# A change to a kernel

A Trainium2 kernel in raw Bass. Each change is traced through the code before it is run; then its result is given, and at the end why.

## The inputs

From the reference program:

~~~python
D_MODEL = 1024
BATCH = 1
SEQ = 256
DEPTH = 2
EPS = 1e-6
GLA_HEADS = 4
GLA_DK = 128
GLA_DV = 256
GLA_GATE_RANK = 16
GLA_GATE_TAU = 16.0
GLA_CHUNK = 64
GLA_PROJ = GLA_HEADS * (2 * GLA_DK + 2 * GLA_DV) + GLA_GATE_RANK
SWA_HEADS = 16
SWA_KV_HEADS = 4
SWA_GROUP = SWA_HEADS // SWA_KV_HEADS
SWA_HEAD_DIM = 64
SWA_WINDOW = 128
SWA_BLOCK = 128
ROT_DIM = SWA_HEAD_DIM // 4
ROPE_THETA = 500000.0
PEER_HEADS = 8
PEER_N_KEYS = 128
PEER_EXPERTS = PEER_N_KEYS * PEER_N_KEYS
PEER_TOPK = 16
PEER_QDIM = 256
PEER_BLOCK = 128
CHUNK = 64
Q_BLOCK = 128
D_FF = 4 * D_MODEL
A_HEADS = 4
A_DQK = 128
A_DV = D_MODEL // A_HEADS
B_HEADS = 8
B_NOPE = 128
B_ROPE = 64
B_VDIM = D_MODEL // B_HEADS
B_QLORA = 384
B_KVLORA = 256
ROPE_THETA_2 = 10000.0
N_A = DEPTH // 2
N_B = DEPTH - N_A
A_PROJ = A_HEADS * (2 * A_DQK + A_DV) + D_MODEL + 2 * A_HEADS
_drawn_inputs = setup_inputs
def setup_inputs(seed=0):
    out = dict(first_inputs(seed))
    for name, value in second_inputs(seed + 1).items():
        if name != "x":
            out[name + "_2"] = value
    return out
def setup_inputs(seed=0):
    import zlib
    import numpy as np
    out = dict(_drawn_inputs(seed))
    spreads = {}
    factors = {'norm_g': 3.314,
     'gla_b_g2': 4.359,
     'gla_norm_g': 7.062,
     'kv_mod_b': 6.407,
     'kv_norm_g': 8.0,
     'swa_sinks': 8.0,
     'mod_b_2': 2.682,
     'norm_g_2': 3.094,
     'a_head_norm_2': 8.0,
     'b_q_norm_2': 8.0,
     'kv_mod_b_2': 8.0,
     'kv_norm_2': 8.0,
     'kv_lora_norm_2': 8.0}
    for name, (base, spread) in spreads.items():
        noise = np.random.default_rng([zlib.crc32(name.encode()), seed]).standard_normal(out[name].shape)
        drawn = base * np.exp(spread * noise) if base else spread * noise
        out[name] = __import__('jax').numpy.asarray(drawn.astype(out[name].dtype))
    for name, factor in factors.items():
        out[name] = (out[name] * factor).astype(out[name].dtype)
    return out
~~~

## The kernel

This version passes the check below. Parts that the changes do not touch are left out, as marked.

~~~python
from contextlib import ExitStack
import numpy as np
import concourse.bass as bass
from concourse import mybir
from concourse.alu_op_type import AluOpType as ALU
ACT = mybir.ActivationFunctionType
AX = mybir.AxisListType.X
F32 = mybir.dt.float32
I32 = mybir.dt.int32
U32 = mybir.dt.uint32
F32R = mybir.dt.float32r
BF16 = mybir.dt.bfloat16
P = 128
D = 1024
DC = D // P
SEQ = 256
# ... lines 17 to 19 left out
RING = 2
# ... lines 21 to 24 left out
CHUNK = 64
SWA_H, SWA_KV, SWA_D = 16, 4, 64
# ... lines 27 to 29 left out
LORA_Q, LORA_KV, NOPE, ROPE, MLA_H = 384, 256, 128, 64, 8
FF = 4096
# ... lines 32 to 39 left out
START = {}
# ... lines 41 to 43 left out
    START[_name] = N_SLABS
# ... lines 45 to 50 left out
TILES = 128
TILE0 = {}
# ... lines 53 to 55 left out
        TILE0[_name] = _at
        _at += 2 * _n
STRIPS = 28
FIRST_STRIPS = 6
LOOP_STRIPS = 6
MOD1 = [0, 6]
# ... lines 62 to 64 left out
SH1, SC1, G1, SH2, SC2, G2 = range(6)
V_STRIPS = [[6, 7, 8, 12, 13, 9], [14, 15, 16, 17, 18, 22]]
SIDE_STRIPS = {"swa": [10, 11], "ml": [19, 20, 21, 26, 27], "mla": [23, 24, 25]}
ORDER = (list(range(FIRST_STRIPS)) + V_STRIPS[0] + SIDE_STRIPS["swa"] + V_STRIPS[1] + SIDE_STRIPS["ml"]
         + SIDE_STRIPS["mla"])
assert sorted(ORDER) == list(range(STRIPS))
PLACE = [ORDER.index(n) for n in range(STRIPS)]
# ... lines 72 to 74 left out
N_COLS = 0
# ... lines 76 to 91 left out
def build(nc, io, marks):
    new_marks = {}
    with ExitStack() as ctx:
        def sb(name, shape, dt=F32):
            return ctx.enter_context(nc.sbuf_tensor(name, shape, dt))
        def sem(name):
# ... lines 98 to 106 stand in the diff
        cols = sb("cols", [P, N_COLS])
        rows = sb("rows", [P, N_ROWS_KEPT])
        subk = sb("subk", [P, 2, 2, KEYS])
        w_gates = sb("w_gates", [P, DC, 8])
        modc = sb("modc", [P, STRIPS, 8])
        c_act = sb("c_act", [P, 16])
        scale_c = sb("scale_c", [P, 8])
# ... lines 114 to 116 left out
        zeros = sb("zeros", [P, P])
        iota = sb("iota", [P, P])
        band = sb("band", [P, 2 * P])
        after = sb("after", [P, 2 * P])
# ... lines 121 to 124 left out
        ps = ctx.enter_context(nc.psum_tensor("ps", [P, 8, BANK], F32))
# ... lines 126 to 128 left out
        split_hi = sb("split_hi", [P, 2, D], F32R)
        split_lo = sb("split_lo", [P, 2, D], F32R)
        with ExitStack() as scope:
# ... lines 132 to 139 stand in the diff
        gate_lo = sb("gate_lo", [P, 2, SEQ], F32R)
# ... lines 141 to 160 left out
        yT = common.take(DC, SEQ)
        LAYER = common.at
        kept = gate[:, LAYER:LAYER + NT * D].rearrange("p (a b) -> p a b", a=NT)
        vector_steps, scalar_steps, tensor_steps, gpsimd_steps = (
# ... lines 165 to 177 stand in the diff
        first_mod_used = sem("first_mod_used")
        mod_landed = [sem("mod_landed0"), sem("mod_landed1")]
        mod_used = sem("mod_used")
        strip_added = sem("strip_added")
        strip_summed = sem("strip_summed")
        strip_stored = sem("strip_stored")
        u_drained, u_copied, u_added = sem("u_drained"), sem("u_copied"), sem("u_added")
        hot_rows, hot_cols = sem("hot_rows"), sem("hot_cols")
        hot_equal = sem("hot_equal")
        mlp_drained, mlp_squared, hid_made = sem("mlp_drained"), sem("mlp_squared"), sem("hid_made")
        hid_hi_made = sem("hid_hi_made")
        routes_full = sem("routes_full")
        out_written = sem("out_written")
# ... lines 191 to 193 left out
            def step(self, mark=None):
                self.n += 1
                if mark:
                    new_marks[mark] = (self.key, self.n)
                return 1
            def wait_ge(self, semaphore, value):
                if self.seen.get(id(semaphore), 0) < value:
                    self.seen[id(semaphore)] = value
                    self.eng.wait_ge(semaphore, value)
        def when(mark):
            key, value = marks.get(mark, ("V", 1))
            return sems[key], value
# ... lines 206 to 217 left out
        ang = G0.take(NT, 40)
# ... lines 219 to 234 stand in the diff
        def first_mod_loads(eng, strips):
            for s in strips:
                for k in range(DC):
                    if s:
                        eng.wait_ge(first_mod_used, (s - 1) * DC + k + 1)
                    eng.dma_start(first_mod[:, k, :], io["mod"][s * DC + k]).then_inc(first_mod_landed[s >= 2][k], 16)
        def first_mod_vector(v, strips):
            v.wait_ge(*when("c_act"))
            for s in strips:
                acc = first_acc[:, s % 2, :]
                if s >= 2:
                    v.wait_ge(*when(f"first_strip{s - 2}.sum"))
                for k in range(DC):
                    v.eng.wait_ge(first_mod_landed[s >= 2][k], 16 * (s + 1 - 2 * (s >= 2)))
                    w = first_mod[:, k, :]
                    if k == 0:
                        ins = nc.vector.tensor_scalar(acc, w, c_act[:, 0:1], None, ALU.mult)
                    else:
                        v.eng.wait_ge(first_mod_used, s * DC + k)
                        ins = nc.vector.scalar_tensor_tensor(out=acc, in0=w, scalar=c_act[:, k:k + 1], in1=acc,
                                                             op0=ALU.mult, op1=ALU.add)
                    ins.then_inc(first_mod_used, 1)
        def first_mod_store(v, strips, bank):
            v.wait_ge(*when(f"first_strip{strips[1]}.sum"))
            for n, s in enumerate(strips):
                nc.vector.tensor_tensor(modc[:, s, :], ps_reg(bank, 8 * n, 8),
                                        cols[:, COLS["mod_b"] + 8 * s:COLS["mod_b"] + 8 * s + 8], ALU.add) \
                    .then_inc(vector_steps, v.step(f"first_strip{s}"))
        def strip_sum_tensor(acc, bank, at=0):
# ... lines 264 to 267 left out
        def first_mod_tensor(t, strips, bank):
            for mark in free[bank]:
                t.wait_ge(*when(mark))
            for n, s in enumerate(strips):
                t.eng.wait_ge(first_mod_used, (s + 1) * DC)
                strip_sum_tensor(first_acc[:, s % 2, :], bank, 8 * n) \
                    .then_inc(tensor_steps, t.step(f"first_strip{s}.sum"))
            free[bank] = [f"first_strip{strips[1]}"]
# ... lines 276 to 374 left out
        def stats_scalar(a, name, after, src=None, n=D, parts=NT):
# ... lines 376 to 390 left out
        def std_scalar(a, name, parts=NT):
            a.wait_ge(*when(f"{name}.var"))
            nc.scalar.activation(stat[:, 32:32 + parts], stat[:, 16:16 + parts], ACT.Sqrt) \
                .then_inc(scalar_steps, a.step(f"{name}.std"))
        def norm_scalar(a, name, after):
            stats_scalar(a, name, after)
            std_scalar(a, name)
            a.wait_ge(*when(f"{name}.rstd"))
# ... lines 399 to 407 stand in the diff
            turned_vector(v, name, hT, lambda c: scale_c[:, c:c + 1], lambda c: modc[:, PLACE[sh], c:c + 1])
        def turn_tensor(t, name, src, ready, bank=0, chunks=DC):
            for c in range(chunks):
                b = bank + c // 2
                if c % 2 == 0:
                    for mark in free[b]:
                        t.wait_ge(*when(mark))
                for i in range(NT):
                    for mark in ready(i, c):
# ... lines 417 to 422 left out
        def turned_vector(v, name, dst, mul=None, add=None, bank=0, chunks=DC, out=None):
            for c in range(chunks):
                v.wait_ge(*when(f"{name}.turned{c // 2}"))
                src = ps[:, bank + c // 2, (c % 2) * SEQ:(c % 2 + 1) * SEQ]
                if mul is None:
                    ins = nc.vector.tensor_copy(dst[:, c, :], src)
                elif add is None:
                    ins = nc.vector.tensor_scalar(dst[:, c, :], src, mul(c), None, ALU.mult)
                else:
                    ins = nc.vector.tensor_scalar(dst[:, c, :], src, mul(c), add(c), ALU.mult, ALU.add)
                ins.then_inc(vector_steps, v.step(f"{out or name}.T{c}"))
# ... lines 434 to 439 left out
        def gemm_T(t, name, weights, blocks, chunks, src, ready, bank=0, nbanks=4):
            per = min(blocks, 4 if chunks == 3 else SLAB // (chunks * P))
            for b in range(blocks):
                s = START[weights] + b // per
                w = slab(t, s) if b % per == 0 else ring[:, s % RING, :]
                bk = bank + (b // 2) % nbanks
# ... lines 446 to 460 left out
        def gemm_M(t, name, weights, chunks, per, width, src, ready, bank=0):
# ... lines 462 to 485 left out
        def residual_vector(v, name, ready, bank=0, scale=None, returned=0):
# ... lines 487 to 662 left out
        def gla_scalar(a):
            for g in range(4):
                a.wait_ge(*when(f"gla_qk.full{g}"))
                dst = (q if g < 2 else k)[:, 2 * (g % 2):2 * (g % 2) + 2, :].rearrange("p a b -> p (a b)")
# ... lines 667 to 695 left out
            for i in range(NT):
                for g in range(2):
                    bk = 2 * i + g
# ... lines 699 to 706 left out
        def gla_vector(v):
# ... lines 708 to 760 left out
            for n in range(NCH - 1):
                bk = 4 + 2 * (n % 2)
# ... lines 763 to 824 left out
        assert B.at <= 4224
# ... lines 826 to 839 stand in the diff
            ins.then_inc(lo_free, 1)
        def parts_sum_vector(dst, bank):
            src = ps[:, bank:bank + 2, :].rearrange("p a (q n) -> p a n q", q=2)
            return nc.vector.tensor_reduce(dst.rearrange("p (a n) -> p a n", a=2), src, AX, ALU.add)
        def split_gemm_T(t, name, weights, blocks, parts):
            for b in range(blocks):
                tile = TILE0[weights] + b
                bk = b % 4
# ... lines 848 to 857 stand in the diff
        def peer_score_tensor(t, l):
            split_gemm_T(t, f"pq{l}", f"peer_q{l}", 2 * PEER_H, h_parts)
            for i in range(NT):
                for g in range(2 * PEER_H):
                    bk = 4 + (4 * i + g // 4) % 4
# ... lines 863 to 868 left out
                    if g % 4 == 3:
                        ins.then_inc(tensor_steps, t.step(f"sc{l}.full{i}{g // 4}"))
# ... lines 871 to 875 left out
            def u_slab(i, j):
                t.eng.wait_ge(u_drained, i * 8 + (l * 68 + j + 1))
                for e in range(2):
                    tile = first_tile + 2 * j + e
                    out = ps[:, j % 4, e * SEQ:(e + 1) * SEQ]
                    t.eng.wait_ge(hi_made, i * 16 + (tile + 1))
                    for part in (hT_hi, hT_lo):
# ... lines 883 to 889 stand in the diff
                        if c == 0:
                            ins.then_inc(hi_free, 1)
                    ins.then_inc(lo_free, 1)
            with t.eng.Fori(0, 3) as i:
# ... lines 894 to 900 left out
            def routed(i):
                for j in range(8):
                    routes_group_tensor(t, i * 8 + (2 * l * GROUPS + j - GROUPS), j % 2)
                    t.eng.wait_ge(u_added, i * 8 + (l * 32 + j - 31))
                    if j == 1:
                        t.eng.wait_ge(u_drained, l * 68 + 36)
# ... lines 907 to 913 stand in the diff
            t.seen.clear()
# ... lines 915 to 917 left out
        def split_hi_scalar(a, name, i, j, e, per=4):
            tile = TILE0[name] + 2 * j + e
            s = START[name] + j
            slot = s % RING
            if name in ("v0", "v1"):
                a.eng.wait_ge(lo_free, i * (2 * per) + (tile + 1))
                nc.scalar.activation(gate_hi[:, e, :], at(gate, i, 2 * per * SEQ, (2 * j + e) * SEQ, SEQ), ACT.Copy)
# ... lines 925 to 941 stand in the diff
            v.eng.wait_ge(hi_made, i * 16 + (tile + 1))
            v.eng.wait_ge(lo_free, i * 16 + (tile + 1))
            if name in ("v0", "v1"):
# ... lines 945 to 951 stand in the diff
            a.wait_ge(x_kept, 16 * (l + 1))
            for c in range(DC):
                a.wait_ge(*when(f"n2_{l}.T{c}"))
                nc.scalar.activation(hT_hi[:, c, :], hT[:, c, :], ACT.Copy) \
                    .then_inc(scalar_steps, a.step(f"pq{l}.hi{c}"))
            for g in range(8):
                for e in range(2):
                    if g < 7:
                        split_hi_scalar(a, f"peer_q{l}", 0, g + 1, e)
            for i in range(NT):
                for g in range(4):
                    a.wait_ge(*when(f"sc{l}.full{i}{g}"))
                    nc.scalar.activation(scores[:, i, 4 * g:4 * g + 4, :].rearrange("p a b -> p (a b)"),
                                         ps[:, 4 + g, :], ACT.Copy).then_inc(scalar_steps, a.step(f"sc{l}.out{i}{g}"))
            for j in range(4):
                nc.scalar.activation(stat[:, 60 + j:61 + j], zeros[:, 0:1], ACT.Copy).then_inc(u_drained, 1)
            def drain(i, j):
                a.eng.wait_ge(lo_free, i * 16 + (TILE0[f"u{l}"] + 2 * j + 4))
# ... lines 970 to 990 left out
            def step(i, first=False):
                for j in range(8):
                    for e in range(2):
                        split_hi_scalar(a, f"u{l}", i, j, e, 8)
                    if j:
                        drain(i, j - 1)
                    elif not first:
                        drain(i - 1, 7)
                    if j == 4 and isinstance(i, int) and i == 3:
                        a.wait_ge(*when(f"chosen{l}"))
                        w = e_sel[:, 2, :, :].rearrange("p a b -> p (a b)")
                        nc.scalar.activation(w, w, ACT.Exp).then_inc(scalar_steps, a.step(f"weights{l}.exp"))
# ... lines 1003 to 1022 left out
            nc.vector.max_index(idx[:, 8:16], vals[:, 8:16], left).then_inc(vector_steps, v.step())
        def peer_choose_vector(v, l):
            for c in range(DC):
                v.wait_ge(*when(f"pq{l}.hi{c}"))
                nc.vector.tensor_tensor(hT_lo[:, c, :], hT[:, c, :], hT_hi[:, c, :].bitcast(F32), ALU.subtract) \
                    .then_inc(vector_steps, v.step(f"pq{l}.lo{c}"))
            for g in range(8):
                v.wait_ge(*when(f"pq{l}.full{g}"))
                parts_sum_vector(peer_qT[:, 2 * g:2 * g + 2, :].rearrange("p a b -> p (a b)"), 2 * (g % 2)) \
                    .then_inc(vector_steps, v.step(f"pq{l}.out{g}"))
            for i in range(NT):
                for g in range(4):
                    v.wait_ge(*when(f"sc{l}.out{i}{g}"))
# ... lines 1036 to 1140 left out
        def routes_merge_vector(v, p, i, j):
            v.eng.wait_ge(routes_full, i * 8 + (p * GROUPS + j + 1))
            gv = gate[:, :].rearrange("p (n t) -> p n t", t=SEQ)[:, (p % 2) * HALF:(p % 2 + 1) * HALF, :]
            if isinstance(i, int):
                dst = gv[:, :, 64 * i + 8 * j:64 * i + 8 * j + 8]
            else:
                dst = gv[:, :, bass.ds(i * 64 + 8 * j, 8)]
            nc.vector.tensor_tensor(dst, dst, ps[:, 5 + j % 2, :].rearrange("p (t n) -> p n t", t=8),
                                    ALU.mult).then_inc(banks_free, 1)
        STRIP_CHUNKS = [[0], [1], [2], [3, 4], [5], [6], [7], []]
        def routed_slab_vector(v, name, l, i, j, first, with_strip=False):
            odd = name[0] == "v"
# ... lines 1153 to 1159 stand in the diff
                v.eng.wait_ge(u_drained, (l + 1) * 68 if odd else l * 68 + 4 + 32)
            if not odd and not (first and j == 0):
# ... lines 1162 to 1164 left out
            elif not first:
# ... lines 1166 to 1168 left out
        def u_sum_vector(v, l, i, j):
# ... lines 1170 to 1172 left out
            nc.vector.tensor_tensor(u, u, ps[:, bank:bank + 2, SEQ:2 * SEQ], ALU.add).then_inc(u_added, 1)
# ... lines 1174 to 1204 left out
        def routes_group_tensor(t, n_group, r):
# ... lines 1206 to 1208 left out
            for n in range(8):
                for m in range(W_PARTS):
                    ins = nc.tensor.matmul(ps[:, 5 + r % 2, n * HALF:(n + 1) * HALF], hot_c[r % 2][:, n, :],
# ... lines 1212 to 1228 stand in the diff
                        tile = first_tile + 2 * j + e
                        t.eng.wait_ge(hi_made, i * 16 + (tile + 1))
                        for w, g in ((split_hi, gate_hi), (split_hi, gate_lo), (split_lo, gate_hi)):
# ... lines 1232 to 1238 stand in the diff
                                                           w[:, e, nb * BANK:(nb + 1) * BANK],
                                                           start=False, stop=True, skip_group_check=True)
                                    if n == 0 and nb == 0 and w is split_lo:
                                        ins.then_inc(hi_free, 1)
                        ins.then_inc(lo_free, 1)
# ... lines 1244 to 1290 left out
        def copy_scalar(a, name, dsts, bank, func=ACT.Copy, width=BANK):
# ... lines 1292 to 1318 left out
        def scores_tensor(t, at_, products, ready):
            for mark in ready:
                t.wait_ge(*when(mark))
            for i in range(NT):
                for g in range(at_.groups[i]):
                    bk = at_.bank["s", i, g]
# ... lines 1325 to 1334 left out
        def values_tensor(t, at_, values):
            nm = at_.name
            for i in range(NT):
                for g in range(at_.groups[i]):
                    bk = at_.bank["t", i, g]
# ... lines 1340 to 1349 left out
                for b in range(2):
                    bk = at_.bank["o", i, b]
# ... lines 1352 to 1362 left out
        def softmax_vector(v, at_, dst, scale, mask, sinks=None):
# ... lines 1364 to 1503 left out
        def post_scalar(a, name, bank=0):
# ... lines 1505 to 1511 left out
        def post_vector(v, name, gain, g, row_bank, bank=0):
# ... lines 1513 to 1701 left out
        MLP_STEPS = FF // P // 8
        def mlp_tensor(t, l):
# ... lines 1704 to 1707 left out
            for c in range(DC):
                t.wait_ge(*when(f"m2_{l}.hi{c}"))
                t.wait_ge(*when(f"m2_{l}.lo{c}"))
            with t.eng.Fori(0, MLP_STEPS) as i:
                for j in range(4):
                    t.eng.wait_ge(mlp_drained, i * 4 + (l * 20 + j + 3))
# ... lines 1714 to 1720 stand in the diff
                    t.wait_ge(*when(mark))
# ... lines 1722 to 1724 left out
            def step(i, first):
                for j in range(4):
                    t.eng.wait_ge(hid_made, i * 4 + (l * 16 + j + 1))
                    for e in range(2):
                        tile = TILE0[f"ffn2_{l}"] + 2 * j + e
                        c0 = 2 * j + e
# ... lines 1731 to 1737 stand in the diff
                                    ins = nc.tensor.matmul(ps[:, 4 + 2 * nb + n, :], src,
                                                           w[:, e, nb * BANK:(nb + 1) * BANK],
                                                           start=(first and c0 == 0 and h is hid_hi and w is split_hi),
                                                           stop=True, skip_group_check=True)
                                    if w is split_lo and nb == 0 and n == 0:
                                        ins.then_inc(hi_free, 1)
                        ins.then_inc(lo_free, 1)
# ... lines 1745 to 1749 left out
        def mlp_scalar(a, l, after_):
# ... lines 1751 to 1757 left out
            def hid_hi_scalar(i, j):
                a.eng.wait_ge(mlp_squared, i * 4 + (l * 16 + j + 1))
                hi = hid_hi[:, bass.ds(i * 8 + 2 * j, 2), :].rearrange("p a b -> p (a b)")
                nc.scalar.activation(hi, hid[:, j, :], ACT.Copy).then_inc(hid_hi_made, 1)
            def step(i, first):
                for j in range(4):
                    for e in range(2):
                        split_hi_scalar(a, f"ffn1_{l}", i, j, e)
                    if j:
                        hid_hi_scalar(i, j - 1)
                    elif not first:
                        hid_hi_scalar(i - 1, 3)
            step(0, True)
            with a.eng.Fori(1, MLP_STEPS) as i:
                step(i, False)
            hid_hi_scalar(MLP_STEPS - 1, 3)
            with a.eng.Fori(0, MLP_STEPS) as i:
                for j in range(4):
                    for e in range(2):
# ... lines 1777 to 1782 stand in the diff
            norm_vector(v, f"m2_{l}", col("norm2", 4 * l + 2), MOD2[l] + SC2, MOD2[l] + SH2)
            for c in range(DC):
                v.wait_ge(*when(f"m2_{l}.hi{c}"))
                nc.vector.tensor_tensor(mlp_lo[:, c, :], hT[:, c, :], mlp_hi[:, c, :].bitcast(F32), ALU.subtract) \
                    .then_inc(vector_steps, v.step(f"m2_{l}.lo{c}"))
# ... lines 1788 to 1790 left out
            def square(i, j):
                h = hid[:, j, :]
                v.eng.wait_ge(lo_free, i * 8 + (TILE0[f"ffn1_{l}"] + 2 * j + 4))
                parts_sum_vector(h, 2 * (j % 2)).then_inc(mlp_drained, 1)
                v.eng.wait_ge(mlp_drained, i * 4 + (l * 20 + j + 5))
                nc.vector.scalar_tensor_tensor(out=h, in0=h, scalar=0.0, in1=h, op0=ALU.max, op1=ALU.mult) \
                    .then_inc(mlp_squared, 1)
            def low(i, j):
                hi, lo = (part[:, bass.ds(i * 8 + 2 * j, 2), :].rearrange("p a b -> p (a b)")
# ... lines 1800 to 1817 stand in the diff
        kvT2 = M_.take(DC, SEQ)
# ... lines 1819 to 1833 left out
        def mla_tensor(t):
# ... lines 1835 to 1845 left out
            def products(h, i, kt):
                lo = ROPE * (h // 4)
# ... lines 1848 to 1915 left out
            norm_tensor(t, "n2_1")
# ... lines 1917 to 1923 left out
        def later_scalar(a):
# ... lines 1925 to 1931 left out
            mla_scalar(a)
            mlp_scalar(a, 1, "mla_out.x")
        def later_vector(v):
            swa_vector(v)
            norm_vector(v, "n2_1", col("norm1", 3), MOD1[1] + SC2, MOD1[1] + SH2)
            peer_choose_vector(v, 1)
            peer_routes_vector(v, 1)
            peer_out_vector(v, 1)
            last_norm_vector(v)
            mlstm_vector(v)
# ... lines 1942 to 1944 left out
        block = ctx.enter_context(nc.Block())
# ... lines 1946 to 1951 stand in the diff
                if spans and tiles is None and spans[-1][2] is None:
                    spans[-1] = (spans[-1][0], START[name] + n, None)
                else:
                    spans.append((START[name], START[name] + n, tiles))
# ... lines 1956 to 1962 stand in the diff
                    for e in range(2):
                        if k:
                            before, _, tiles_before = spans[k - 1]
                            sp.wait_ge(*used_up(before, tiles_before, s - RING - before, e))
                        sp.dma_start(ring[:, s % RING, halves[e]], io["stream"][s, :, halves[e]]) \
                            .then_inc(slab_landed[s % RING][e], 16)
                with sp.Fori(1, (end - a) // RING) as i:
                    for j in range(RING):
                        for e in range(2):
                            sp.wait_ge(*used_up(a, tiles, i * RING + (j - RING), e))
                            sp.dma_start(ring[:, (a + j) % RING, halves[e]],
                                         io["stream"][bass.ds(i * RING + (a + j), 1), :, halves[e]]
                                         .rearrange("a p n -> (a p) n")).then_inc(slab_landed[(a + j) % RING][e], 16)
                for s in range(a + (end - a) // RING * RING, end):
                    for e in range(2):
                        sp.wait_ge(*used_up(a, tiles, s - RING - a, e))
                        sp.dma_start(ring[:, s % RING, halves[e]], io["stream"][s, :, halves[e]]) \
                            .then_inc(slab_landed[s % RING][e], 16)
            key, n = marks.get("x.final", ("V", 1))
            sp.wait_ge(sems[key], n)
            sp.dma_start(io["out"], x[:, :, :]).then_inc(out_written, 16)
            sp.wait_ge(out_written, 16)
        @block.gpsimd
        def _(pool):
            g = Steps(pool, "G")
            constants_gpsimd(g)
            first_mod_loads(pool, range(2, FIRST_STRIPS))
            for free_at_first in (hi_free, lo_free, banks_free, u_added):
                pool.sem_inc(free_at_first, 2)
            for l in range(2):
# ... lines 1993 to 2000 stand in the diff
                pool.dma_start(kept, io["x_kept"]).then_inc(x_back, 16)
                g.wait_ge(*when(f"peer{l}.full"))
                side_loads_gpsimd(g, ("swa", "ml")[l])
# ... lines 2004 to 2018 stand in the diff
            peer_out_scalar(a, 0)
            later_scalar(a)
        @block.vector
# ... lines 2022 to 2031 stand in the diff
            peer_choose_vector(v, 0)
            peer_routes_vector(v, 0)
            peer_out_vector(v, 0)
            later_vector(v)
            v.wait_ge(vector_steps, v.n)
            nc.vector.tensor_copy(stat[:, 0:1], stat[:, 0:1]).then_inc(vector_steps, v.step("x.final"))
        @block.tensor
# ... lines 2039 to 2046 stand in the diff
            peer_out_tensor(t, 0)
            later_tensor(t)
    return new_marks
def pack(inputs):
# ... lines 2051 to 2072 left out
    parts = {
# ... lines 2074 to 2120 left out
def kernel(**inputs):
# ... lines 2122 to 2125 left out
    for _ in range(2):
        nc = bacc.Bacc("TRN2", target_bir_lowering=False, num_devices=1)
        io = {name: nc.dram_tensor(f"in_{name}", a.shape, mybir.dt.from_np(a.dtype), kind="ExternalInput").ap()
              for name, a in arrays.items()}
        io["out"] = nc.dram_tensor("out_x", (P, NT, D), F32, kind="ExternalOutput").ap()
        io["x_kept"] = nc.dram_tensor("x_kept", (P, NT, D), F32, kind="Internal").ap()
# ... lines 2132 to 2135 left out
~~~

## The check

Each version is built for the chip and then run in the instruction-level simulator with its race detector on. The run must end, and the outputs must be finite and agree with the reference within bounds. A version can fail by a data race, a semaphore race, a deadlock, NaN or inf, wrong values, a read of memory that it has not written, or a refusal by the build. The simulator fills memory that was never written with NaN and refuses most reads of bytes that still belong to an earlier tile.

## Change 1, to the kernel above

~~~diff
--- before.py
+++ after.py
@@ -98,9 +98,9 @@
             return ctx.enter_context(nc.semaphore(name))
         with ExitStack() as scope:
             scope.enter_context(nc.sbuf_tensor("mlp_room", [P, MLP_ROOM], F32))
-            mlp_parts = scope.enter_context(nc.sbuf_tensor("mlp_parts", [P, 2, DC, SEQ], F32R))
+            mlp_parts = scope.enter_context(nc.sbuf_tensor("mlp_parts", [P, DC, 2, SEQ], F32R))
             hid_hi, hid_lo = (scope.enter_context(nc.sbuf_tensor(n, [P, FF // P, SEQ], F32R)) for n in ("hid_hi", "hid_lo"))
-        mlp_lo, mlp_hi = mlp_parts[:, 0, :, :], mlp_parts[:, 1, :, :]
+        mlp_lo, mlp_hi = mlp_parts[:, :, 0, :], mlp_parts[:, :, 1, :]
         gate = sb("gate", [P, KEYS * SEQ])
         ring = sb("ring", [P, RING, SLAB])
         small = sb("small", [P, 4224])
@@ -132,8 +132,8 @@
             hT = scope.enter_context(nc.sbuf_tensor("hT", [P, DC, SEQ], F32))
             x = scope.enter_context(nc.sbuf_tensor("x", [P, NT, D], F32))
         with ExitStack() as scope:
-            h_parts = scope.enter_context(nc.sbuf_tensor("h_parts", [P, 2, DC, SEQ], F32R))
-        hT_lo, hT_hi = h_parts[:, 0, :, :], h_parts[:, 1, :, :]
+            h_parts = scope.enter_context(nc.sbuf_tensor("h_parts", [P, DC, 2, SEQ], F32R))
+        hT_lo, hT_hi = h_parts[:, :, 0, :], h_parts[:, :, 1, :]
         mod_w = sb("mod_w", [P, 2, D])
         mod_acc = sb("mod_acc", [P, D])[:, :]
         gate_hi = sb("gate_hi", [P, 2, SEQ], F32R)
@@ -165,13 +165,14 @@
             sem("vector_steps"), sem("scalar_steps"), sem("tensor_steps"), sem("gpsimd_steps"))
         slab_landed = [[sem(f"slab_landed{j}_{e}") for e in range(2)] for j in range(RING)]
         slab_used = sem("slab_used")
-        hi_made, lo_made = sem("hi_made"), sem("lo_made")
+        hi_made = sem("hi_made")
+        lo_made = [sem("lo_made_even"), sem("lo_made_odd")]
         gate_lo_made = sem("gate_lo_made")
         hi_free, lo_free = sem("hi_free"), sem("lo_free")
         banks_free = sem("routes_banks_free")
         x_kept, x_back = sem("x_kept"), sem("x_back")
         sems = {"V": vector_steps, "A": scalar_steps, "T": tensor_steps, "G": gpsimd_steps, "S": slab_used, "L": lo_free}
-        inputs_landed = sem("inputs_landed")
+        cols_landed, inputs_landed = sem("cols_landed"), sem("inputs_landed")
         gla_in_landed = sem("gla_inputs_landed")
         head_norm_landed = sem("head_norm_landed")
         first_mod_landed = [[sem(f"first_mod_landed_{q}{k}") for k in range(DC)] for q in ("scalar", "gpsimd")]
@@ -219,16 +220,16 @@
         angq = G0.take(NT, 40)
         GLA_AT = G0.at
         def load_inputs_sync(sp):
-            sp.dma_start(cols[:, :], io["cols"]).then_inc(inputs_landed, 16)
+            sp.dma_start(cols[:, :], io["cols"]).then_inc(cols_landed, 16)
+            sp.dma_start(x[:, :, :], io["x"]).then_inc(inputs_landed, 16)
             sp.dma_start(rows[:, :], io["rows"][0, 0:N_ROWS_KEPT].partition_broadcast(P)).then_inc(inputs_landed, 16)
             sp.dma_start(pos_i[:, :], io["pos"]).then_inc(inputs_landed, 16)
             sp.dma_start(subk[:, :, :, :], io["subk"]).then_inc(inputs_landed, 16)
             sp.dma_start(w_gates[:, :, :], io["w_gates"]).then_inc(inputs_landed, 16)
-            sp.dma_start(x[:, :, :], io["x"]).then_inc(inputs_landed, 16)
             sp.dma_start(gla_wgl, io["w_gl"]).then_inc(inputs_landed, 16)
             sp.dma_start(gla_wg2[0:16], io["w_g2"]).then_inc(inputs_landed, 16)
             sp.dma_start(gla_ng, io["rows"][0, ROWS["gla_norm"]:ROWS["gla_norm"] + DV].partition_broadcast(P)).then_inc(inputs_landed, 16)
-        ALL_INPUTS = 9 * 16
+        ALL_INPUTS = 8 * 16
         def col(name, i=0):
             return cols[:, COLS[name] + 8 * i:COLS[name] + 8 * i + 8]
         mod_slots = [mod_w[:, k, :] for k in range(2)]
@@ -399,9 +400,13 @@
             nc.scalar.activation(xn[:, 1, :], x[:, 1, :], ACT.Copy, scale=stat[:, 49:50]) \
                 .then_inc(scalar_steps, a.step(f"{name}.xn1"))
         def norm_vector(v, name, gain, sc, sh):
+            norm_first_vector(v, name)
+            norm_rest_vector(v, name, gain, sc, sh)
+        def norm_first_vector(v, name):
             rstd_vector(v, name)
             nc.vector.tensor_scalar(xn[:, 0, :], x[:, 0, :], stat[:, 48:49], None, ALU.mult) \
                 .then_inc(vector_steps, v.step(f"{name}.xn0"))
+        def norm_rest_vector(v, name, gain, sc, sh):
             nc.vector.scalar_tensor_tensor(out=scale_c[:, :], in0=modc[:, PLACE[sc], :], scalar=1.0, in1=gain,
                                            op0=ALU.add, op1=ALU.mult).then_inc(vector_steps, v.step())
             v.wait_ge(vector_steps, v.n)
@@ -826,14 +831,19 @@
         def tile_by_parts_tensor(t, bank, e, parts, lo_tiles, ready=None):
             def w(split, c):
                 return split[:, e, c * P:(c + 1) * P]
+            if ready is None:
+                for c in range(DC):
+                    nc.tensor.matmul(ps[:, bank, :], w(split_hi, c), parts[:, c, :, :].rearrange("p a n -> p (a n)"),
+                                     start=(c == 0), stop=False, skip_group_check=True)
+            else:
+                for n in (1, 0):
+                    for c in range(DC):
+                        ready(n, c)
+                        nc.tensor.matmul(ps[:, bank, n * SEQ:(n + 1) * SEQ], w(split_hi, c), parts[:, c, n, :],
+                                         start=(n == 1 and c == 0), stop=False, skip_group_check=True)
+            t.eng.wait_ge(lo_made[e], lo_tiles)
             for c in range(DC):
-                if ready is not None:
-                    ready(c)
-                nc.tensor.matmul(ps[:, bank, :].rearrange("p (a n) -> p a n", a=2), w(split_hi, c), parts[:, :, c, :],
-                                 start=(c == 0), stop=False, skip_group_check=True)
-            t.eng.wait_ge(lo_made, lo_tiles)
-            for c in range(DC):
-                ins = nc.tensor.matmul(ps[:, bank, SEQ:2 * SEQ], w(split_lo, c), parts[:, 1, c, :],
+                ins = nc.tensor.matmul(ps[:, bank, SEQ:2 * SEQ], w(split_lo, c), parts[:, c, 1, :],
                                        start=False, stop=(c == DC - 1), skip_group_check=True)
                 if c == 0:
                     ins.then_inc(hi_free, 1)
@@ -848,10 +858,9 @@
                 for mark in free[bk]:
                     t.wait_ge(*when(mark))
                 t.eng.wait_ge(hi_made, tile + 1)
-                def ready(c):
-                    t.wait_ge(*when(f"{name}.hi{c}"))
-                    t.wait_ge(*when(f"{name}.lo{c}"))
-                tile_by_parts_tensor(t, bk, b % 2, parts, tile + 1, ready)
+                def ready(n, c):
+                    t.wait_ge(*when(f"{name}.{('lo', 'hi')[n]}{c}"))
+                tile_by_parts_tensor(t, bk, b % 2, parts, tile // 2 + 1, None if b else ready)
                 free[bk] = [f"{name}.out{b // 2}"]
                 if b % 2:
                     new_marks[f"{name}.full{b // 2}"] = ("L", 2 + tile + 1)
@@ -883,7 +892,7 @@
                         for c in range(DC):
                             nc.tensor.matmul(out, split_hi[:, e, c * P:(c + 1) * P], part[:, c, :],
                                              start=(part is hT_hi and c == 0), stop=False)
-                    t.eng.wait_ge(lo_made, i * 16 + (tile + 1))
+                    t.eng.wait_ge(lo_made[e], i * 8 + (tile // 2 + 1))
                     for c in range(DC):
                         ins = nc.tensor.matmul(out, split_lo[:, e, c * P:(c + 1) * P], hT_hi[:, c, :],
                                                start=False, stop=(c == DC - 1))
@@ -907,7 +916,7 @@
                     for e in range(2):
                         tile = first_tile + 2 * j + e
                         t.eng.wait_ge(hi_made, i * 16 + (tile + 1))
-                        tile_by_parts_tensor(t, (2 * j + e) % 4, e, h_parts, i * 16 + (tile + 1))
+                        tile_by_parts_tensor(t, (2 * j + e) % 4, e, h_parts, i * 8 + (tile // 2 + 1))
             t.eng.wait_ge(u_drained, l * 68 + 34)
             with t.eng.Fori(4, 8) as i:
                 routed(i)
@@ -925,17 +934,19 @@
             a.eng.wait_ge(slab_landed[slot][e], i * (8 * per) + 16 * (s // RING + 1))
             a.eng.wait_ge(hi_free, i * (2 * per) + (tile + 1))
             nc.scalar.activation(split_hi[:, e, :], ring[:, slot, e * D:(e + 1) * D], ACT.Copy).then_inc(hi_made, 1)
-        def split_lo_gpsimd(g, name, i0, i1):
-            g.eng.wait_ge(lo_made, i0 * 8 + TILE0[name])
-            with g.eng.Fori(i0, i1) as i:
+        def split_lo_gpsimd(g, name, steps):
+            for e in range(2):
+                if TILE0[name]:
+                    g.eng.wait_ge(lo_made[e], TILE0[name] // 2)
+            with g.eng.Fori(0, steps) as i:
                 for j in range(4):
                     slot = (START[name] + j) % RING
-                    for e in range(2):
+                    for e in range(1 if name[0] == "f" else 2):
                         tile = TILE0[name] + 2 * j + e
                         g.eng.wait_ge(hi_made, i * 8 + (tile + 1))
                         g.eng.wait_ge(lo_free, i * 8 + (tile + 1))
                         nc.gpsimd.tensor_tensor(split_lo[:, e, :], ring[:, slot, e * D:(e + 1) * D],
-                                                split_hi[:, e, :].bitcast(F32), ALU.subtract).then_inc(lo_made, 1)
+                                                split_hi[:, e, :].bitcast(F32), ALU.subtract).then_inc(lo_made[e], 1)
             g.seen.clear()
         def split_lo_vector(v, name, i, j, e):
             tile = TILE0[name] + 2 * j + e
@@ -945,7 +956,7 @@
                 nc.vector.tensor_tensor(gate_lo[:, e, :], at(gate, i, 16 * SEQ, (2 * j + e) * SEQ, SEQ),
                                         gate_hi[:, e, :].bitcast(F32), ALU.subtract).then_inc(gate_lo_made, 1)
             nc.vector.tensor_tensor(split_lo[:, e, :], ring[:, (START[name] + j) % RING, e * D:(e + 1) * D],
-                                    split_hi[:, e, :].bitcast(F32), ALU.subtract).then_inc(lo_made, 1)
+                                    split_hi[:, e, :].bitcast(F32), ALU.subtract).then_inc(lo_made[e], 1)
         def peer_score_scalar(a, l):
             for e in range(2):
                 split_hi_scalar(a, f"peer_q{l}", 0, 0, e)
@@ -1153,7 +1164,8 @@
             p = 2 * l + odd
             routes_group_vector(v, p, i, j, first)
             if first and j == 0 and not odd:
-                v.eng.wait_ge(lo_made, TILE0[name] + TILES // 2)
+                for e in range(2):
+                    v.eng.wait_ge(lo_made[e], (TILE0[name] + TILES // 2) // 2)
             for e in range(2):
                 split_lo_vector(v, name, i, j + (0 if odd else 32), e)
             if first and j == 1:
@@ -1212,17 +1224,18 @@
                                            hot_r[r % 2][m][:, n, :], start=(m == 0), stop=(m == W_PARTS - 1))
             ins.then_inc(routes_full, 1)
         def peer_out_tensor(t, l):
-            t.eng.wait_ge(u_added, (l + 1) * 32 + 2)
-            for b in range(4):
-                for n in range(4):
-                    nc.tensor.matmul(ps[:, b, n * P:(n + 1) * P], zeros[:, :], zeros[:, :], start=(n == 0), stop=True,
-                                     skip_group_check=True)
             first_tile = TILE0[f"v{l}"]
             before = LOOP_STRIPS * DC * l
             def body(i, routes, strip):
                 for j in range(8):
                     if routes:
                         routes_group_tensor(t, i * 8 + ((2 * l + 1) * GROUPS + j), j % 2)
+                    if isinstance(i, int) and i == j == 0:
+                        t.eng.wait_ge(u_added, (l + 1) * 32 + 2)
+                        for b in range(4):
+                            for n in range(4):
+                                nc.tensor.matmul(ps[:, b, n * P:(n + 1) * P], zeros[:, :], zeros[:, :], start=(n == 0),
+                                                 stop=True, skip_group_check=True)
                     if j == 7 and strip:
                         strip_sum(t, i * DC + (before - DC))
                     for e in range(2):
@@ -1232,7 +1245,7 @@
                             if g is gate_lo:
                                 t.eng.wait_ge(gate_lo_made, i * 16 + (TILES * l + 2 * j + e + 1))
                             if w is split_lo:
-                                t.eng.wait_ge(lo_made, i * 16 + (tile + 1))
+                                t.eng.wait_ge(lo_made[e], i * 8 + (tile // 2 + 1))
                             for n in range(NT):
                                 for nb in range(2):
                                     ins = nc.tensor.matmul(ps[:, 2 * nb + n, :], g[:, e, n * P:(n + 1) * P],
@@ -1714,7 +1727,7 @@
                     for e in range(2):
                         tile = TILE0[f"ffn1_{l}"] + 2 * j + e
                         t.eng.wait_ge(hi_made, i * 8 + (tile + 1))
-                        tile_by_parts_tensor(t, (2 * j + e) % 4, e, mlp_parts, i * 8 + (tile + 1))
+                        tile_by_parts_tensor(t, (2 * j + e) % 4, e, mlp_parts, i * 4 + (tile // 2 + 1))
             t.seen.clear()
             for b in range(4, 8):
                 for mark in free[b]:
@@ -1731,7 +1744,7 @@
                         t.eng.wait_ge(hi_made, i * 8 + (tile + 1))
                         for w, h in ((split_hi, hid_hi), (split_hi, hid_lo), (split_lo, hid_hi)):
                             if w is split_lo:
-                                t.eng.wait_ge(lo_made, i * 8 + (tile + 1))
+                                t.eng.wait_ge(lo_made[e], i * 4 + (tile // 2 + 1))
                             for nb in range(2):
                                 for n in range(NT):
                                     src = h[:, 8 * i + c0, n * P:(n + 1) * P]
@@ -1777,6 +1790,12 @@
                         split_hi_scalar(a, f"ffn2_{l}", i, j, e)
             a.seen.clear()
             post_scalar(a, f"f2_{l}", 4)
+        def ffn_lo_vector(v, name, i, j):
+            tile = TILE0[name] + 2 * j + 1
+            v.eng.wait_ge(hi_made, i * 8 + (tile + 1))
+            v.eng.wait_ge(lo_free, i * 8 + (tile + 1))
+            nc.vector.tensor_tensor(split_lo[:, 1, :], ring[:, (START[name] + j) % RING, D:2 * D],
+                                    split_hi[:, 1, :].bitcast(F32), ALU.subtract).then_inc(lo_made[1], 1)
         def mlp_vector(v, l):
             if l == 1:
                 side_stores_vector(v, "mla", 7)
@@ -1800,18 +1819,23 @@
                           for part in (hid_hi, hid_lo))
                 v.eng.wait_ge(hid_hi_made, i * 4 + (l * 16 + j + 1))
                 nc.vector.tensor_tensor(lo, hid[:, j, :], hi.bitcast(F32), ALU.subtract).then_inc(hid_made, 1)
+            def hidden(i, j, first=False):
+                ffn_lo_vector(v, f"ffn1_{l}", i, j)
+                if j or not first:
+                    square(i if j else i - 1, (j - 1) % 4)
+                if j >= 2 or not first:
+                    low(i if j >= 2 else i - 1, (j - 2) % 4)
             for j in range(4):
-                square(0, j)
-                if j:
-                    low(0, j - 1)
+                hidden(0, j, True)
             with v.eng.Fori(1, MLP_STEPS) as i:
                 for j in range(4):
-                    square(i, j)
-                    if j:
-                        low(i, j - 1)
-                    else:
-                        low(i - 1, 3)
-            low(MLP_STEPS - 1, 3)
+                    hidden(i, j)
+            square(MLP_STEPS - 1, 3)
+            for j in (2, 3):
+                low(MLP_STEPS - 1, j)
+            with v.eng.Fori(0, MLP_STEPS) as i:
+                for j in range(4):
+                    ffn_lo_vector(v, f"ffn2_{l}", i, j)
             v.seen.clear()
             post_rest_vector(v, f"f2_{l}", 0, bank=4)
         M_ = Area(gate, LAYER)
@@ -1946,6 +1970,7 @@
         @block.sync
         def _(sp):
             load_inputs_sync(sp)
+            first_mod_loads(sp, (1,))
             spans = []
             for name, n in PLAN:
                 tiles = TILE0.get(name)
@@ -1956,7 +1981,7 @@
             def used_up(a, tiles, n, e):
                 if tiles is None:
                     return slab_used, n + (PLAIN[a])
-                return lo_made, n * 2 + (tiles + e + 1)
+                return lo_made[e], n + (tiles // 2 + 1)
             halves = [slice(e * D, (e + 1) * D) for e in range(2)]
             for k, (a, end, tiles) in enumerate(spans):
                 for s in (a, a + 1):
@@ -1993,8 +2018,8 @@
                 for i in range(NT):
                     g.wait_ge(*when(f"n2_{l}.xn{i}"))
                 pool.dma_start(io["x_kept"], x[:, :, :]).then_inc(x_kept, 16)
-                split_lo_gpsimd(g, f"peer_q{l}", 0, 2)
-                split_lo_gpsimd(g, f"u{l}", 0, 8)
+                split_lo_gpsimd(g, f"peer_q{l}", 2)
+                split_lo_gpsimd(g, f"u{l}", 8)
                 strip_loads_gpsimd(pool, l)
                 pool.wait_ge(lo_free, TILE0[f"v{l}"] + 2 + (LAYER + NT * D) // SEQ)
                 pool.wait_ge(x_kept, 16 * (l + 1))
@@ -2004,15 +2029,16 @@
             for name in ("ffn1_0", "ffn2_0", "ffn1_1", "ffn2_1"):
                 if name == "ffn1_1":
                     side_loads_gpsimd(g, "mla")
-                split_lo_gpsimd(g, name, 0, 4)
+                split_lo_gpsimd(g, name, 4)
         @block.scalar
         def _(act):
             a = Steps(act, "A")
+            first_mod_loads(act, (0,))
+            act.wait_ge(cols_landed, 16)
+            nc.scalar.activation(c_act[:, :], cols[:, 0:16], ACT.Silu).then_inc(scalar_steps, a.step("c_act"))
             act.wait_ge(inputs_landed, ALL_INPUTS)
-            nc.scalar.activation(c_act[:, :], cols[:, 0:16], ACT.Silu).then_inc(scalar_steps, a.step("c_act"))
-            first_mod_loads(act, (0, 1))
+            norm_scalar(a, "n1", [])
             trig_scalar(a)
-            norm_scalar(a, "n1", [])
             gla_scalar(a)
             norm_scalar(a, "n2_0", ["gla_out.x"])
             peer_score_scalar(a, 0)
@@ -2022,10 +2048,13 @@
         def _(dve):
             v = Steps(dve, "V")
             v.wait_ge(*when("constants"))
+            first_mod_vector(v, (0,))
+            norm_first_vector(v, "n1")
+            first_mod_vector(v, (1,))
+            first_mod_store(v, (0, 1), 4)
+            v.wait_ge(vector_steps, v.n)
+            norm_rest_vector(v, "n1", col("norm1", 0), MOD1[0] + SC1, MOD1[0] + SH1)
             trig_vector(v)
-            first_mod_vector(v, (0, 1))
-            first_mod_store(v, (0, 1), 0)
-            norm_vector(v, "n1", col("norm1", 0), MOD1[0] + SC1, MOD1[0] + SH1)
             first_mod_vector(v, (2, 3))
             gla_vector(v)
             norm_vector(v, "n2_0", col("norm1", 1), MOD1[0] + SC2, MOD1[0] + SH2)
@@ -2039,8 +2068,8 @@
         def _(pe):
             t = Steps(pe, "T")
             t.wait_ge(*when("constants"))
-            first_mod_tensor(t, (0, 1), 0)
             norm_tensor(t, "n1")
+            first_mod_tensor(t, (0, 1), 4)
             gla_tensor(t)
             norm_tensor(t, "n2_0")
             peer_score_tensor(t, 0)
~~~

### Trace

1. The hunks in order.
 - `mlp_parts` and `h_parts` go from `[P, 2, DC, SEQ]` to `[P, DC, 2, SEQ]`, and the lo and hi views follow.
 - `lo_made` becomes two semaphores by parity, and `cols_landed` is new.
 - In the input loads, cols gets its own semaphore, x moves up, and `ALL_INPUTS` becomes 128.
 - `norm_vector` is split in two.
 - `tile_by_parts_tensor` uses a flat moving operand, or hi columns then lo columns when `ready` is given. `split_gemm_T` passes `ready` only for b = 0.
 - The `lo_made` waits in u, routed, v, ffn1, ffn2, SP and `routed_slab_vector` are halved.
 - `split_lo_gpsimd` takes only even tiles for ffn; `ffn_lo_vector` takes the odd ones.
 - The zeroing matmuls of `peer_out_tensor` on banks 0-3 move behind the first routes group.
 - The square/low order in `mlp_vector` is rewritten.
 - At the start, strip 0 is loaded from ACT and strip 1 from SP; the norm precedes trig; strip sums 0 and 1 use bank 4.

2. Layout. Each part tensor still has 4096 words. `parts[:, c, :, :].rearrange("p a n -> p (a n)")` is 512 contiguous words, lo then hi, so output columns 0-255 take lo products and 256-511 take hi products. The split_lo pass adds `parts[:, c, 1, :]` into `SEQ:2 * SEQ`, still hi. One bank and 512 columns is legal. The views keep the `[:, c, :]` form for writers and for `part[:, c, :]` in `u_slab`. This holds.

3. Does anything lie over `h_parts`? Its scope closes, and then `mod_w` (2048 words), `mod_acc` (1024), `gate_hi` (512) and `gate_lo` (512) are allocated, which sums to the same 4096 words. So `mod_w` formerly lay over hT_lo and now lies over chunks 0-3 of both parts. The first v write of `gate_hi` comes from the scalar queue. The u drain there waits `lo_free` >= 112 + TILE0 + 14 + 4 for (7, 7), which is 2 + 128 u tiles consumed, and the 68 counts of `u_drained` per layer (4 plus 64) put every drain on that queue. So `gate_hi` is ordered. The `mod_w` load waits inside `strip_loads_gpsimd`, whose body is left out. If that wait covered only hT_lo's last reads, the new overlay would race. No printed line shows that.

4. Overlay writes in layer 1. `pq1.hi{c}` waits `n2_1.T{c}`, a vector step after `swa_vector`, so earlier reads of `mod_w` by that engine precede it. Closed by `a.wait_ge(*when(f"n2_{l}.T{c}"))`.

5. Start flags with `ready`. The order is n = 1 then n = 0, with start only on n = 1, c = 0. The Trainium skill's PSUM page says the first flag clears bits over the whole bank, and a later matmul without it overwrites where the bit is clear. Columns 0-255 are therefore overwritten at n = 0, c = 0, then summed; columns 256-511 keep accumulating. For b >= 1 `ready` is None, but b = 0 already waited for all eight hi and eight lo marks on the same queue.

6. Parity counts. `TILE0` grows by `2 * _n`, so each start is even. For tile T of parity e, T//2 + 1 tiles of that parity are made once T is made. Tile 17 gives 9 odd tiles (1, 3, ..., 17). Loop strides 16 and 8 become 8 and 4. SP waits for tile `tiles + 2n + e`, which gives n + tiles//2 + 1, and a span's first refill uses n = len - 2. The vector engine's start on the u tiles waits (TILE0 + 64)//2 after gpsimd's 8 × 8 = 64 u tiles. All agree.

7. Can increments from two engines blur a wait? Gpsimd begins each span with `lo_made[e]` >= `TILE0[name] // 2`. The vector's odd ffn tiles wait `lo_free` >= tile + 1; with the initial 2, tile - 2 is consumed, and the tensor engine had waited for its lo. So increments of one parity are chained. `hi_free` still fires on a matmul behind the `lo_made[e]` wait, so split_hi is not overwritten before its subtract.

8. ffn loop by hand. `hidden(0, 0, True)` does lo 0; j = 1: lo 1, square 0; j = 2: lo 2, square 1, low 0; j = 3: lo 3, square 2, low 1. At i = 1, j = 0: lo, square(0, 3), low(0, 2); j = 1: lo, square(1, 0), low(0, 3). The last trip ends with square 2 and low 1, and the tail does square 3, low 2 and low 3. Every slot occurs once.

9. Deadlock there? Tensor group j needs `mlp_drained` j + 3, which is 4 initial plus squares through j - 2, done in `hidden(j - 1)`. Lo j needs tile 2j - 1 consumed, which needs lo j - 1. Square j - 1 waits `lo_free` = 2j + 2 + TILE0, tile 2j - 1 consumed. Scalar splits j before `hid_hi` j - 1, and low j - 2 needs `hid_hi` j - 2. No cycle. Overwriting `hid[j]` comes three `hidden` calls after its low. The ffn2 lo loop follows the last low, so `hid_made` is complete.

10. Zeroing. It keeps its `u_added` wait and stands before the first v matmul if body is called with integer 0. The calls are left out; `i * DC + (before - DC)` with the `strip` flag fits a peeled first trip. Routes groups write banks 5 and 6, disjoint from 0-3.

11. Start sequence. The `inputs_landed` list is x, rows, pos, subk, w_gates, w_gl, w_g2, ng: 8 × 16. Vector reads of cols come after `c_act`, which scalar issues after `cols_landed`. Strip 1's DMA to slot k waits `first_mod_used` k + 1, hence after the vector saw 16 on that landed semaphore; the 32 wait is unambiguous. The Trainium skill's DMA page warns about two DMAs in flight on one semaphore, and these two are never in flight together.

12. Cycle at the start? Vector: strip 0, rstd, xn0, strip 1, store. Scalar: loads, c_act, norm, trig. Tensor: turns into banks 0-3, then sums in bank 4. The store waits for sums, which wait for xn0 and xn1, both earlier. Trig needs only engines already past the norm. `v.wait_ge(vector_steps, v.n)` orders modc before `scale_c`.

13. Bank 4 reuse: GLA products wait for `n1.T` marks, vector steps later than the store, so bank 4 is read out before GLA touches it. `stats_scalar` no longer runs behind trig; any gpsimd constant it reads is in left-out lines.

14. Weighing: no printed line gives a fault. The riskiest new access is odd-tile `split_lo[:, 1, :]` written by the vector, closed by `v.eng.wait_ge(lo_free, i * 8 + (tile + 1))`. The remaining doubts are the unseen `mod_w` wait over the interleaved `h_parts` and the unseen constant reads of `stats_scalar`; either would be a data race. The forecast is a pass.

Verdict before the run: it passes the check (chance of passing: 75 in 100).

### Result

The version failed with a data race.

~~~text
RaceCondition: Single-core race (core 0)
WRITE(h_parts) without proper synchronization with prior op WRITE(hT) which is DVE instruction #158, but this WRITE is only synchronized with DVE instructions through #157.
Prior Instruction I-4981 : DVE TensorScalarPtr out=[dt.float32@hT_set+256:[[2048, 128], [1, 256]]] in=[dt.float32@ps_set+256:[[4096, 128], [1, 256]], dt.float32@scale_c_set+1:[[8, 128], [1, 1]], dt.float32@modc_set+25:[[224, 128], [1, 1]]] op0=AluOpType.mult reverse0=False op1=AluOpType.add reverse1=False apply_transpose=False is_tensor_scalar_addr=False is_scalar_tensor_tensor=False is_tensor_tensor_scan=False negate_second_output=False  update:S[vector_steps]++1
Current Instruction I-1657 : ACT Activation wait:S[vector_steps]>=109 out=[dt.float32r@h_parts_set+256:[[4096, 128], [1, 256]]] in=[dt.float32@hT_set:[[2048, 128], [1, 256]], 0, 1, 0] func=ActivationFunctionType.Copy  update:S[scalar_steps]++1
~~~

## Trying a fix

The prior instruction, DVE #158, writes `hT` words 256-511, chunk 1. The current one, an ACT copy waiting `vector_steps` >= 109, is synchronized only through #157, reads `hT` chunk 0 and writes `h_parts` words 256-511. The scope of `hT` (2048 words) and `x` (2048) closes before `h_parts` (4096) is allocated, so it starts at `hT`. Formerly lo lay in place over `hT` and hi over the saved `x`. The change's `[P, DC, 2, SEQ]` puts hi 0 on chunk 1 of `hT`, not yet consumed. Waiting for T1 alone would still destroy that chunk before its own split. The repair tried here restores both halves while keeping chunk-first indexing: a permuted view does so, and the matmul must accept its gap. `mlp_parts` does not lie over `hT` and keeps the interleaving.

~~~diff
--- before.py
+++ after.py
@@ -133,6 +133,7 @@
             x = scope.enter_context(nc.sbuf_tensor("x", [P, NT, D], F32))
         with ExitStack() as scope:
-            h_parts = scope.enter_context(nc.sbuf_tensor("h_parts", [P, DC, 2, SEQ], F32R))
-        hT_lo, hT_hi = h_parts[:, :, 0, :], h_parts[:, :, 1, :]
+            h_parts = scope.enter_context(nc.sbuf_tensor("h_parts", [P, 2, DC, SEQ], F32R))
+        hT_lo, hT_hi = h_parts[:, 0, :, :], h_parts[:, 1, :, :]
+        h_parts = h_parts[:, :, :, :].rearrange("p a c n -> p c a n")
         mod_w = sb("mod_w", [P, 2, D])
         mod_acc = sb("mod_acc", [P, D])[:, :]
@@ -834,5 +835,5 @@
             if ready is None:
                 for c in range(DC):
-                    nc.tensor.matmul(ps[:, bank, :], w(split_hi, c), parts[:, c, :, :].rearrange("p a n -> p (a n)"),
+                    nc.tensor.matmul(ps[:, bank, :].rearrange("p (a n) -> p a n", a=2), w(split_hi, c), parts[:, c, :, :],
                                      start=(c == 0), stop=False, skip_group_check=True)
             else:
~~~

Hi chunks again land on `x`, after `x_kept`, and each lo chunk replaces only the `hT` chunk it has just read. The view gives the matmuls the same parts by chunk, and the two-dimensional output form is the one that passed before. Space is unchanged, and `mod_w` lies over lo alone again. The risks are a left-out use of `h_parts` and a later fault in the new feed-forward schedule or `lo_made` counts. A pass is likelier than not. Chance of passing: 77 in 100.

The patched version passed the check.

The run confirms the cause and the patched version, which was not run on a chip. The patch cures the fault: each lo write again replaces only its own source, and no order is added. It gives up the interleaved layout of `h_parts` and its flat moving operand; `mlp_parts` keeps its layout. No other printed place needs mending. Neither hunk was tested alone.

## Why change 1 failed

Storage of a closed scope goes to the next allocation, by the order of the `with ExitStack() as scope:` blocks, so a chunk may be written only once what lies under it has been written and read for the last time. Before the change, `pq{l}.hi{c}` ordered the in-place subtraction and `a.wait_ge(x_kept, 16 * (l + 1))` guarded the hi writes. A chip would be harmed (not run): either hi 0 or the source of hi 1 is destroyed, whichever engine writes last.

The trace in hindsight. Step 2 is right about shapes and column order, but its "This holds" settles no more than that: it did not ask which bytes the new chunks cover. Step 3 asked only what is allocated after `h_parts` and missed what was allocated before it, though `hT = scope.enter_context(...)` and `x = scope.enter_context(...)` are printed directly above. The `x_kept` wait in front of the hi writes was a further sign that `h_parts` covers `x`.

Step 4 quoted `a.wait_ge(*when(f"n2_{l}.T{c}"))` but tested it only against `mod_w`. That wait covers the chunks up to c and no later one, while for c below 4 the hi write lands on chunk 2c + 1.

Step 14's "no printed line gives a fault" is therefore false. Its doubt about the `mod_w` wait over the interleaved parts stays open, since the patched version puts the old layout back. The order around `stats_scalar` is untouched by the patch, and the patched version passed with it. The parity counts, the ffn schedule and the `lo_free` sums recount correctly.

To carry over. When a buffer's axes are reordered, map each new chunk in words onto every tensor whose closed scope gave it those bytes, earlier ones included, and check that each write is ordered after the last use of the bytes under it, as an in-place update is when it writes only the chunk it has just read for the last time.
